# A change to a kernel

A Trainium2 kernel in raw Bass. Each change is traced through the code before it is run; then its result is given, and at the end why.

## The inputs

From the reference program:

~~~python
D_MODEL = 1024
BATCH = 1
SEQ = 128
DEPTH = 2
DEC_BATCH = 1
DEC_SEQ = 512
PAST_LEN = 128
GRID_W = 64
HEAD_DIM = 64
H_A = 4
H_B = 8
H_C = 8
KV_C = 2
NA_KH = 8
NA_KW = 16
ROPE_THETA = 10000.0
N_EXPERTS = 16
N_GROUPS = 4
EXPERTS_PER_GROUP = N_EXPERTS // N_GROUPS
TOP_K = 2
D_EXPERT = 256
Q_BLOCK = 128
N_BRANCH = 3
BRANCH_W = H_B * HEAD_DIM
LN_EPS = 1e-5
RMS_EPS = 1e-6
IN_SPLITS = (2 * H_A * HEAD_DIM, 2 * H_A * HEAD_DIM, H_A * 2 * HEAD_DIM,
             H_B * HEAD_DIM, H_B * HEAD_DIM, H_B * HEAD_DIM,
             H_C * HEAD_DIM, KV_C * HEAD_DIM, KV_C * HEAD_DIM)
V_PIECES = (2, 5, 8)
kernel_name = 'hybrid_diffusion_parallel_mixer_step'
~~~

The reference program's inputs, by name, type and shape:

~~~text
x_prompt: float32 [1, 128, 1024]
x_sample: float32 [1, 512, 1024]
c: float32 [1, 1024]
cache_a_k: float32 [1, 2, 128, 2, 4, 64]
cache_a_v: float32 [1, 2, 128, 4, 128]
cache_b_k: float32 [1, 2, 128, 8, 64]
cache_b_v: float32 [1, 2, 128, 8, 64]
cache_c_k: float32 [1, 2, 128, 2, 64]
cache_c_v: float32 [1, 2, 128, 2, 64]
c_ctx: float32 [1024]
w_mod: float32 [2, 1024, 6144]
b_mod: float32 [2, 6144]
w_in: float32 [2, 1024, 3840]
w_gate: float32 [2, 1024, 3072]
b_gate: float32 [2, 3072]
lam: float32 [2, 4, 64]
a_subln: float32 [2, 128]
rpb: float32 [2, 8, 15, 31]
c_qnorm: float32 [2, 64]
c_knorm: float32 [2, 64]
w_br: float32 [2, 3, 512, 1024]
w_o: float32 [2, 1024, 1024]
ln_g: float32 [2, 2, 1024]
ln_b: float32 [2, 2, 1024]
w_router: float32 [1024, 16]
router_bias: float32 [16]
moe_w1: float32 [2, 16, 1024, 256]
moe_w3: float32 [2, 16, 1024, 256]
moe_w2: float32 [2, 16, 256, 1024]
~~~

## The kernel

This version passes the check below. Parts that the changes do not touch are left out, as marked.

~~~python
import math
import numpy as np
import concourse.bass as bass
from concourse import mybir
from contextlib import ExitStack
D = 1024
KB = D // 128
DEPTH = 2
LAT = 4
NT = LAT + 1
CTX = LAT
TOK = NT * 128
LTOK = LAT * 128
HD = 64
NE = 16
DE = 256
GRID_W, ROWS, NA_KW = 64, 8, 16
GW = GRID_W // LAT
# ... lines 19 to 52 left out
MOE0 = WALL.index(("w1", 0))
# ... lines 54 to 59 stand in the diff
    order = []
# ... lines 61 to 77 left out
PRELOADED = 3
# ... lines 79 to 97 left out
def loads_by(layer, i):
    first = PRELOADED if layer else 0
# ... lines 100 to 104 left out
def stores(layer, e, n):
    return layer * len(range(n, NB, 2)) + len(range(n, e, 2))
# ... lines 107 to 124 left out
def build_kernel(nc, A, OUT):
    f32, bf16, u32, i32 = mybir.dt.float32, mybir.dt.bfloat16, mybir.dt.uint32, mybir.dt.int32
    ALU, ACT, AX = mybir.AluOpType, mybir.ActivationFunctionType, mybir.AxisListType
    ctx = ExitStack()
    def sb(name, shape):
        return ctx.enter_context(nc.sbuf_tensor(name, shape, f32))
    sems = []
    def sem(name):
        s = ctx.enter_context(nc.semaphore(name))
        sems.append(s)
        return s
    with ctx:
# ... lines 137 to 139 left out
        ident = sb("ident", [128, 128])
# ... lines 141 to 155 left out
        nlam = sb("nlam", [128, 1])
# ... lines 157 to 163 stand in the diff
        idx = ctx.enter_context(nc.sbuf_tensor("idx", [128, NE + 1], u32))
        yrow = ctx.enter_context(nc.sbuf_tensor("yrow", [128, 2, NT], u32))
        ovi = ctx.enter_context(nc.sbuf_tensor("ovi", [128, EXTRA + 1], i32))
        small_i = sb("small_i", [128, 2])
# ... lines 168 to 173 left out
        small = sb("small", [128, 64])
        R = sb("R", [128, 27136])
        def area(start, size):
            return R[:, start:start + size]
        QT = area(0, 2560).rearrange("p (b t) -> p b t", b=4)
        KT = area(2560, 3072).rearrange("p (s t) -> p s t", s=4)
        V = area(5632, 3072).rearrange("p (t e) -> p t e", t=6)
        P = area(8704, 2560).rearrange("p (s a k) -> p s a k", s=2, a=2)
        oT = area(11264, 2560).rearrange("p (b t) -> p b t", b=4)
        PT = area(13824, 1280).rearrange("p (a k) -> p a k", a=2)
        MB = area(15104, 2560).rearrange("p (s k) -> p s k", s=2)
# ... lines 185 to 198 left out
        lnst = area(26112, 16 * NT).rearrange("p (t a) -> p t a", t=NT)
# ... lines 200 to 208 left out
        ovq = area(12960, 6 * 64).rearrange("p (a c) -> p a c", a=6)
# ... lines 210 to 221 left out
        zf = zT[:].rearrange("p k t -> p (k t)")
        xg = zf[:, 0:3072].rearrange("p (s n) -> p s n", s=3)
        xgT = zf[:, 3072:5120].rearrange("p (s k t) -> p s k t", s=2, k=KB)
        ysb = area(0, 2048).rearrange("p (s n) -> p s n", s=2)
        he = area(2048, 512).rearrange("p (s m t) -> p s m t", s=2, m=2)
        sig = area(2560, 256).rearrange("p (m t) -> p m t", m=2)
        hot = area(10240, 640).bitcast(bf16).rearrange("p (s t n) -> p s t n", s=2, t=NT)
        slot_w = area(2816, NB * NE).rearrange("p (b e) -> p b e", b=NB)
# ... lines 230 to 240 stand in the diff
        score_all = ps[:, 0:4, :].rearrange("p b n -> p (b n)")
        pair_score = score_all[:, 0:1792].rearrange("p (a n) -> p a n", a=2)[:, :, 0:640]
# ... lines 243 to 248 stand in the diff
        ident_in, xt_in = sem("identity_loaded"), [sem(f"x_tile_loaded_{t}") for t in range(NT)]
# ... lines 250 to 253 left out
        count_in = sem("counting_loaded")
# ... lines 255 to 263 left out
        a_n, v_first = sem("normed_x_ready"), sem("x_centred")
# ... lines 265 to 270 left out
        v_chain = sem("dve_chain")
# ... lines 272 to 274 left out
        mrow_out = sem("mod_rows_stored")
# ... lines 276 to 281 stand in the diff
        pe_rank, pe_idx, pe_xg = sem("ranks_counted"), sem("slots_filled"), sem("tokens_transposed")
        v_h2, v_rt, v_hot, v_idx, v_nmr = sem("h2_ready"), sem("chosen_ready"), sem("slot_onehot_ready"), sem("slot_tokens_ready"), sem("mean_ready")
        v_yrow, v_ov = sem("output_rows_ready"), sem("extra_blocks_ready")
# ... lines 285 to 290 left out
        a_gsel, v_y = sem("latent_gate_taken"), sem("expert_output_kept")
# ... lines 292 to 295 left out
        v_lam, v_x = sem("lambda_dots"), sem("x_final")
# ... lines 297 to 303 left out
            def step(self, ins, s, wait=True):
                ins.then_inc(s, 1)
                self.n[s.num] = self.n.get(s.num, 0) + 1
                if wait:
                    self.eng.wait_ge(s, self.n[s.num])
# ... lines 309 to 340 left out
        def chunk_banks(c):
            br, kind, i, n = c
# ... lines 343 to 369 left out
        MB_ZERO = (256, 896)
# ... lines 371 to 384 left out
        def scale_power(pool, ch, t):
            pool.wait_ge(v_lnv, t + 1)
            ch.step(nc.gpsimd.tensor_tensor(lnst[:, t, 15:16], small[:, 32 + t:33 + t], half[:, 0:1], ALU.pow), g_rs)
# ... lines 388 to 396 left out
        def mod_columns(ch, src):
# ... lines 398 to 402 left out
            term = small[:, 40:56].rearrange("p (k v) -> p k v", v=2)
            gain, offset = (lncol[:, a, :].unsqueeze(2).to_broadcast([128, KB, 2]) for a in range(2))
            ch.step(nc.vector.tensor_tensor(term, scale, offset, ALU.mult), v_chain)
            ch.step(nc.vector.tensor_tensor(shift, shift, term, ALU.add), v_chain)
            ch.step(nc.vector.tensor_tensor(scale, scale, gain, ALU.mult), v_mod)
        y_all = A["y_rows"].rearrange("b p n -> (b p) n")
        def fetch_outputs(pool, t):
# ... lines 410 to 415 stand in the diff
            for t in range(4):
                fetch_outputs(pool, t)
            scale_power(pool, ch, 0)
            fetch_outputs(pool, 4)
            for t in range(1, NT):
                scale_power(pool, ch, t)
# ... lines 422 to 431 left out
        def keep_gated(ch, e, w, s):
            ch.step(nc.vector.scalar_tensor_tensor(ysb[:, e % 2, :], flat(4, 1024), w, gsel[e % 2], ALU.mult, ALU.mult), s)
# ... lines 434 to 441 left out
        for layer in range(DEPTH):
            pieces, n_pieces = STREAM[layer], len(STREAM[layer])
            last_layer = layer + 1 == DEPTH
            tail_slots = [slot_of(layer, i) for i in range(n_pieces - 3, n_pieces)]
            with nc.Block() as block:
                @block.sync
                def _(sp):
                    if layer == 0:
                        sp.dma_start(cs[:], A["cs"]).then_inc(cs_in, 16)
                        sp.dma_start(sel[:], A["sel"]).then_inc(sel_in, 16)
                    def slot_free(i):
                        j = held_by(layer, i)
                        if j is not None:
                            by_dve, count = taken_by(layer, j)
                            sp.wait_ge(v_freed if by_dve else freed, count)
                    def load(i, lay, at):
                        s = slot_of(layer, i)
                        sp.dma_start(ring[:, s, :], A["wall"][lay, at]).then_inc(full[s], 16)
                    if layer:
                        for t in range(NT):
                            sp.wait_ge(yt_in[t], 32)
                    for i in range(PRELOADED if layer else 0, n_pieces - 3):
                        slot_free(i)
                        lay, what = pieces[i]
                        load(i, lay, WALL.index(what))
                    sp.wait_ge(v_ov, 1)
                    first = sp.value_load(ovi[0:1, 0:1], min_val=0, max_val=3 * (NE - 1))
                    for n, i in enumerate(range(n_pieces - 3, n_pieces)):
                        slot_free(i)
                        load(i, layer, first + (MOE0 + n))
                    if last_layer:
                        sp.dma_start(rowsF[:], A["last_rows"]).then_inc(last_rows_in, 16)
                    if not last_layer:
                        for n in range(PRELOADED):
                            slot_free(n_pieces + n)
                            lay, what = STREAM[layer + 1][n]
                            load(n_pieces + n, lay, WALL.index(what))
                    last = n_pieces + (0 if last_layer else PRELOADED)
                    for i in range(last - SLOTS, last):
                        sp.wait_ge(full[slot_of(layer, i)], 16 * loads_by(layer, i))
                @block.gpsimd
                def _(pool):
                    ch = Chain(pool)
# ... lines 485 to 491 stand in the diff
                        pool.wait_ge(y_init, 16 * len(range(1, EXTRA, 4)))
                        fetch_and_scale(pool, ch, layer - 1)
                    def powers(dst, src):
                        ch.step(nc.gpsimd.tensor_tensor(dst, src, half[:, 0:dst.shape[1]], ALU.pow), g_sq)
                    def load_bias(b):
                        pool.dma_start(WB[:], A["bias"][layer, 2 * b:2 * b + 2].rearrange("s p r u -> p s r u")).then_inc(bias_in, 16)
# ... lines 498 to 507 left out
                    for br in range(3):
# ... lines 509 to 511 left out
                        elif layer:
                            for t in range(NT):
                                pool.wait_ge(a_n, t + 1)
                            pool.dma_start(A["x_state"].rearrange("t p n -> p t n"), x[:]).then_inc(x_out, 16)
                        pool.dma_start(KT[:, 0:ns, 640:768], A["cache_kT"][layer, br][:, 0:ns, :]).then_inc(cache_k_in, 16)
                        pool.dma_start(V[:, 5, 0:vw], A["cache_v"][layer, br][:, 0:vw]).then_inc(cache_v_in, 16)
                        if br == 1:
                            if layer == 0:
                                pool.wait_ge(consts_in, 16 * len(names))
# ... lines 521 to 526 stand in the diff
                        for c in CHUNKS[br]:
# ... lines 528 to 534 left out
                            if typ == "k" and turned(c):
                                pool.wait_ge(a_copy, AU.index(PU.index((br, c, units(c) - 1))) + 1)
                                pool.dma_start(OUT["bk"][layer].rearrange("p (b t) -> p b t", b=4), KT[:, :, LTOK:TOK]).then_inc(new_k_out, 16)
# ... lines 538 to 565 left out
                    pool.dma_start(rows[:], A["rows"][layer]).then_inc(rows_in, 16)
# ... lines 567 to 575 left out
                    if not last_layer:
                        pool.wait_ge(v_z, 3 * KB)
                        pool.dma_start(par[:], A["par"][layer + 1]).then_inc(next_par_in, 16)
# ... lines 579 to 581 left out
                    def gather(e, s):
                        pool.indirect_dma_start(out=xg[:, s, :], out_offset=None, in_=A["h_rows"],
                                                in_offset=bass.IndirectOffsetOnAxis(ap=idx[:, e:e + 1], axis=0)).then_inc(xg_in[s], 16)
                    pool.wait_ge(h_out[0], 16 * ((NT + 1) // 2))
                    pool.wait_ge(h_out[1], 16 * (NT // 2))
                    def gather_weights(e):
                        if e >= 3:
                            pool.wait_ge(v_y, e - 2)
                        pool.indirect_dma_start(out=slot_w[:, e, :], out_offset=None, in_=A["comb"],
                                                in_offset=bass.IndirectOffsetOnAxis(ap=idx[:, e:e + 1], axis=0)).then_inc(wg_in[e % 3], 16)
# ... lines 592 to 602 left out
                    for n in range(3):
                        pool.wait_ge(wg_in[n], 16 * len(range(n, NB, 3)))
# ... lines 605 to 608 left out
                    if layer == 0:
                        pool.wait_ge(count_in, 16)
# ... lines 611 to 615 left out
                    if not last_layer:
                        pool.wait_ge(next_par_in, 16)
# ... lines 618 to 624 stand in the diff
                    by_pe = [i for i in range(n_pieces) if not summed_by_dve(layer, i)]
                    def take(kind, j=0):
                        i = by_pe[piece[0] + j]
                        assert pieces[i][1][0] == kind, (pieces[i], kind)
# ... lines 629 to 988 left out
                    for t in range(NT):
                        last = nc.tensor.matmul(ps[:, 4, 256:256 + NE], ones[:], selbf[:, t, :], start=t == 0, stop=t == NT - 1)
                    last.then_inc(pe_rank, 1)
                    def fill_slots(e):
# ... lines 993 to 1000 stand in the diff
                        if e:
# ... lines 1002 to 1013 left out
                    def expert_out(e, w):
                        pe.wait_ge(v_he, e + 1)
                        if e:
                            pe.wait_ge(v_y, e)
# ... lines 1018 to 1025 left out
                    for e in range(NB):
# ... lines 1027 to 1040 left out
                        if e + 3 < NB:
# ... lines 1042 to 1047 stand in the diff
                    ch = Chain(act)
                    def gate_lambda():
                        act.wait_ge(v_lam, 2)
                        ch.step(nc.scalar.activation(small[:, 2:4], small[:, 0:2], ACT.Exp), a_lam)
# ... lines 1052 to 1061 left out
                    def store_mod(g):
                        for j in range(STRIPS):
                            q, half_row = divmod(STRIPS * (g - 1) + j, 2)
                            act.dma_start(A["mrows"][:, q, 512 * half_row:512 * half_row + 512], modraw[32 * j:32 * j + 2, :]).then_inc(mrow_out, 16)
                        n_stored[0] += 1
                    def modulate(t):
                        v = int(t == CTX)
                        for k in range(KB // 2 if layer else KB):
# ... lines 1070 to 1074 left out
                            ch.step(nc.scalar.activation(hT[:, k, 128 * t:128 * t + 128], src, ACT.Identity, scale=modcol[:, KB + k, v:v + 1],
                                                         bias=modcol[:, k, v:v + 1]), a_hT)
                    def norm_tile(t):
                        act.wait_ge(v_nmr, t + 1)
                        ch.step(nc.scalar.activation(x[:, t, :], x[:, t, :], ACT.Identity, scale=lnst[:, t, 15:16], bias=lnst[:, t, 14:15]), a_n)
                    if layer == 0:
                        act.dma_start(ident[:], A["ident"]).then_inc(ident_in, 16)
                        for t in range(NT):
                            act.dma_start(x[:, t, :], A["x"][t]).then_inc(xt_in[t], 16)
                        act.dma_start(par[:], A["par"][0]).then_inc(par_in, 16)
# ... lines 1085 to 1103 left out
                    def keep_unit(q):
                        br, c, t = PU[QU[q]]
                        act.wait_ge(pe_tp, q + 1)
                        nb = 2 if c == 7 else 4
# ... lines 1108 to 1112 left out
                    def project(br):
                        if br == 2:
                            act.wait_ge(new_k_out, 32)
                        for c in CHUNKS[br]:
                            for t in range(units(c)):
# ... lines 1118 to 1121 left out
                                if i in AU:
# ... lines 1123 to 1136 left out
                                    elif turned(c):
                                        b, part = divmod(t, 2)
                                        dst, src = (QT if c == 3 else KT)[:, b, 320 * part:320 * part + 320], ps[:, bank_of(i), 0:320]
# ... lines 1140 to 1179 left out
                    def exps(br, i):
# ... lines 1181 to 1188 left out
                        for a in range(2):
                            dst = P[:, i % 2, a, 0:w]
# ... lines 1191 to 1193 left out
                    def keep_probs(br, i, cs_):
                        for c in cs_:
# ... lines 1196 to 1198 left out
                            if i and br == 0:
                                dst, src = PT[:, 0, :], flat(3, 640)
                            else:
                                w = 512 if i == 0 or br == 2 else width(br, lat(i)[1])
                                dst, src = PT[:, c, 0:w], ps[:, 3 + c, 0:w]
                            ch.step(nc.scalar.copy(dst, src), a_pt)
                    def keep_out(u):
                        act.wait_ge(pe_at, u + 1)
                        src = ps[:, 3, :]
                        dst = oT[:, :, 512:640] if u == 0 else oT[:, u - 1, 0:512]
# ... lines 1209 to 1222 left out
                    for br in range(3):
# ... lines 1224 to 1230 left out
                        if layer == 0 and br == 0:
                            for lo in range(NE + 1, NE + EXTRA, 4):
                                n = min(4, NE + EXTRA - lo)
                                act.dma_start(A["y_rows"][lo:lo + n], A["x"][0:n]).then_inc(y_init, 16)
# ... lines 1235 to 1239 left out
                    def store_h2(t):
                        act.wait_ge(v_h2, t + 1)
                        act.dma_start(A["h_rows"][128 * t:128 * t + 128, :], h2[:, t % 2, :]).then_inc(h_out[t % 2], 16)
# ... lines 1243 to 1245 left out
                    for t in range(NT):
                        act.dma_start(x[:, t, :], (A["x_state"] if layer else A["x"])[t]).then_inc(xt_in[t], 16)
# ... lines 1248 to 1266 left out
                    def store_output(e):
                        act.wait_ge(v_y, e + 1)
                        act.dma_start(A["y_rows"][e], ysb[:, e % 2, :]).then_inc(y_out[e % 2], 16)
                    keep_tokens(0)
                    act.wait_ge(v_w, 1)
                    act.dma_start(A["comb"].rearrange("(t p) e -> p t e", p=128), route[:, 7]).then_inc(w_out, 16)
                    gates_ready = 2 + 10 + 2 + (2 if layer else 0)
# ... lines 1274 to 1287 stand in the diff
                    V_ = nc.vector
# ... lines 1289 to 1323 left out
                    if layer == 0:
# ... lines 1325 to 1337 left out
                        lambdas()
# ... lines 1339 to 1345 stand in the diff
                        lambdas()
                        for t in range(NT + 1):
                            if t:
                                negated_mean(t - 1)
                            if t < NT:
                                dve.wait_ge(yt_in[t], 32)
# ... lines 1352 to 1381 left out
                    def unit(i):
# ... lines 1383 to 1402 left out
                        if c == 6:
                            dst = tok[:, q % 2, :].rearrange("p (h d) -> p h d", d=HD)
                        else:
                            both = tok[:, q % 2, 0:256].rearrange("p (h a d) -> p h a d", h=2, a=2)
                            dst = both[:, :, 0, :]
# ... lines 1408 to 1441 left out
                    def next_partials(s):
                        k, v = divmod(s - 1, 2)
# ... lines 1444 to 1449 stand in the diff
                            ins = V_.tensor_scalar(next_acc[v], w, c, None, ALU.mult)
# ... lines 1451 to 1647 left out
                    def op2(dst, a, b, op):
                        ch.step(V_.tensor_tensor(dst, a, b, op), v_chain)
                    def wide(a, n):
                        return a.to_broadcast([128, NT, n])
                    turned_, selv, m_, val, gap, lost = (plane(k) for k in range(6))
# ... lines 1653 to 1677 left out
                    both, w_, rank1, rk1, er = (plane(k) for k in (6, 7, 8, 9, 11))
# ... lines 1679 to 1683 left out
                    def slot_onehot(e):
                        if e >= 2:
                            dve.wait_ge(pe_idx, e - 1)
                        if e == NE:
                            further_ranks(ch, 0)
                            ch.step(V_.tensor_tensor(hot[:, e % 2], route[:, 13, :, 0:1].to_broadcast([128, NT, 128]),
                                                     iota1[:].unsqueeze(1).to_broadcast([128, NT, 128]), ALU.is_equal), v_hot)
                            return
                        ch.step(V_.tensor_tensor(hot[:, e % 2], rk1[:, :, e:e + 1].to_broadcast([128, NT, 128]),
                                                 iota1[:].unsqueeze(1).to_broadcast([128, NT, 128]), ALU.is_equal), v_hot)
# ... lines 1694 to 1699 stand in the diff
                    slot_tokens(0)
# ... lines 1701 to 1711 left out
                    flag, pos, pos2, code = (ovq[:, k, :] for k in range(2, 6))
                    ch.step(V_.tensor_scalar(n_e, ps[:, 4, 256:256 + NE], 1.0, None, ALU.add), v_chain)
                    ch.step(V_.tensor_scalar(rank1, rank, 1.0, None, ALU.add), v_rank)
                    nb = BLOCKS - 1
# ... lines 1716 to 1729 left out
                    for k in range(2):
                        if k == 0:
                            ch.step(V_.tensor_scalar(c3, ebase[:, 1, :].unsqueeze(2).to_broadcast([128, NE, nb]), 3.0, None, ALU.mult), v_chain)
                        else:
                            op2(c3, thr[:, 0:nb].unsqueeze(1).to_broadcast([128, NE, nb]), thr[:, 0:nb].unsqueeze(1).to_broadcast([128, NE, nb]), ALU.max)
                            ch.step(V_.tensor_scalar(c3, c3, -1.0, None, ALU.add), v_chain)
# ... lines 1736 to 1749 stand in the diff
                    ch.step(V_.reduce_max(T[0][:, :, 1:2], val, axis=AX.X), v_chain)
                    op2(T[0][:, :, 0:1], T[0][:, :, 0:1], T[0][:, :, 1:2], ALU.subtract)
# ... lines 1752 to 1757 left out
                    def keep_output(e):
# ... lines 1759 to 1764 left out
                        if stores(layer, e, e % 2):
                            dve.wait_ge(y_out[e % 2], 16 * stores(layer, e, e % 2))
# ... lines 1767 to 1794 left out
            with nc.If(n_extra > 1):
                with nc.Fori(1, n_extra) as j:
                    with nc.Block() as block:
                        @block.sync
                        def _(sp):
                            first = sp.value_load(ovi[0:1, bass.ds(j, 1)], min_val=0, max_val=3 * (NE - 1))
                            for n, s in enumerate(tail_slots):
                                sp.dma_start(ring[:, s, :], A["wall"][layer, first + (MOE0 + n)]).then_inc(full[s], 16)
                            for s in tail_slots:
                                sp.wait_ge(full[s], 16)
                        @block.gpsimd
                        def _(pool):
                            pool.wait_ge(v_idx, 1)
                            pool.indirect_dma_start(out=xg[:, 0, :], out_offset=None, in_=A["h_rows"],
                                                    in_offset=bass.IndirectOffsetOnAxis(ap=idx[:, NE:NE + 1], axis=0)).then_inc(xg_in[0], 16)
                            pool.indirect_dma_start(out=slot_w[:, NE, :], out_offset=None, in_=A["comb"],
# ... lines 1811 to 1822 stand in the diff
                                last = nc.tensor.transpose(ps[:, 2 + k // 4, 128 * (k % 4):128 * (k % 4) + 128],
                                                           xg[:, 0, 128 * k:128 * k + 128], ident[:])
                            last.then_inc(pe_xg, 1)
                            pe.wait_ge(a_xg, 1)
                            for n, s in enumerate(tail_slots[0:2]):
                                pe.wait_ge(full[s], 16)
                                w = ring[:, s, :].rearrange("p (k n) -> p k n", k=KB)
                                for m in range(2):
                                    for k in range(KB):
                                        last = nc.tensor.matmul(ps[:, 0, 128 * (2 * n + m):128 * (2 * n + m) + 128], w[:, k, 128 * m:128 * m + 128],
                                                                xgT[:, 0, k, :], start=k == 0, stop=k == KB - 1)
                            last.then_inc(pe_h, 1)
                            pe.wait_ge(v_he, 1)
                            pe.wait_ge(full[tail_slots[2]], 16)
                            w = ring[:, tail_slots[2], :].rearrange("p (m n) -> p m n", m=2)
                            for n in range(2):
# ... lines 1839 to 1844 stand in the diff
                            nc.scalar.copy(xgT[:, 0].rearrange("p k t -> p (k t)"), flat(2, 1024)).then_inc(a_xg, 1)
                            act.wait_ge(pe_h, 1)
# ... lines 1847 to 1855 stand in the diff
                            further_ranks(ch, bass.ds(j, 1))
                            ch.step(nc.vector.tensor_tensor(hot[:, 0], route[:, 13, :, 0:1].to_broadcast([128, NT, 128]),
# ... lines 1858 to 1863 stand in the diff
                            dve.wait_ge(a_esg, 1)
                            bank = ps[:, 0, :].rearrange("p (j m t) -> p j m t", j=2, m=2)
                            ch.step(nc.vector.scalar_tensor_tensor(sig, sig, 1.0, bank[:, 0], ALU.add, ALU.mult), v_chain)
                            ch.step(nc.vector.scalar_tensor_tensor(he[:, 0], sig, 0.5, bank[:, 1], ALU.mult, ALU.mult), v_he)
                            dve.wait_ge(wg_in[0], 16)
                            extra_weight(ch)
# ... lines 1870 to 1877 stand in the diff
            def _(sp):
                for t in range(NT):
                    sp.wait_ge(v_x, t + 1)
                    sp.dma_start(OUT["y"][t], x[:, t, :]).then_inc(x_out, 16)
                sp.wait_ge(x_out, 16 * NT)
# ... lines 1883 to 1890 stand in the diff
                def squares(t):
                    act.wait_ge(v_nmr, t + 1)
                    ch.step(nc.scalar.activation(Y2[:, t, :], x[:, t, :], ACT.Square, bias=lnst[:, t, 14:15], accum_out=lnst[:, t, 13:14]), a_n)
                for t in range(NT):
                    squares(t)
            @block.vector
# ... lines 1897 to 1904 stand in the diff
                    ch.step(nc.vector.tensor_scalar(small[:, 32 + t:33 + t], lnst[:, t, 13:14], 1.0 / D, LN_EPS, ALU.mult, ALU.add), v_lnv)
                def centred(t):
                    ch.step(nc.vector.scalar_tensor_tensor(x[:, t, :], x[:, t, :], lnst[:, t, 14:15], rowsF[:, 0, :], ALU.add, ALU.mult), v_chain)
                def scaled(t):
                    dve.wait_ge(g_rs, t + 1)
                    ch.step(nc.vector.scalar_tensor_tensor(x[:, t, :], x[:, t, :], lnst[:, t, 15:16], rowsF[:, 1, :], ALU.mult, ALU.add), v_x)
                dve.wait_ge(last_rows_in, 16)
                summed(0)
                for t in range(NT):
                    if t == 0:
                        summed(1)
                    variance(t)
                    centred(t)
                    if t + 2 < NT:
                        summed(t + 2)
                    scaled(t)
# ... lines 1921 to 1932 left out
    return (np.ascontiguousarray(a.transpose(1, 0, 2).astype(np.float32)) for a in (c, s))
# ... lines 1934 to 1947 left out
def lay_out(i):
    f = np.float32
    L = DEPTH
# ... lines 1951 to 1966 left out
    a["rbias"] = np.broadcast_to(i["router_bias"], (128, NE))
# ... lines 1968 to 1978 stand in the diff
        return w.reshape(-1, 128, n1 - n0).transpose(1, 0, 2).reshape(128, -1)
    wall = np.empty((L, len(WALL), 128, PIECE), f)
# ... lines 1981 to 2036 left out
    for b in range(4):
        for m in range(2):
            lo = 64 * m
# ... lines 2040 to 2049 left out
    bias = np.empty((L, 8, ROWS, GW, ROWS, 3 * GW), f)
# ... lines 2051 to 2055 left out
def kernel(**inputs):
    import concourse.bacc as bacc
    from concourse.bass_utils import run_bass_kernel_spmd
    arrays = {"in_" + k: v for k, v in lay_out({k: np.asarray(v) for k, v in inputs.items()}).items()}
    f32 = mybir.dt.float32
    nc = bacc.Bacc("TRN2", target_bir_lowering=False, num_devices=1)
# ... lines 2062 to 2068 stand in the diff
              "bv": (DEPTH, 128, 512), "ck": (DEPTH, 128, 128), "cv": (DEPTH, 128, 128)}
    OUT = {k: nc.dram_tensor("out_" + k, s, f32, kind="ExternalOutput").ap() for k, s in shapes.items()}
    build_kernel(nc, A, OUT)
# ... lines 2072 to 2079 left out
~~~

## The check

Each version is built for the chip and then run in the instruction-level simulator with its race detector on. The run must end, and the outputs must be finite and agree with the reference within bounds. A version can fail by a data race, a semaphore race, a deadlock, NaN or inf, wrong values, a read of memory that it has not written, or a refusal by the build. The simulator fills memory that was never written with NaN and refuses most reads of bytes that still belong to an earlier tile.

## Change 1, to the kernel above

~~~diff
--- before.py
+++ after.py
@@ -54,6 +54,9 @@
 BLOCKS = TOK // 128
 EXTRA = (2 * TOK - 1) // 128
 NB = NE + 1
+ZERO_ROW = (NE + EXTRA) * 128
+UNFILLED = 4096.0
+EARLY = 2
 def mods_behind(n):
     return [(g, k) for g in (1, 2) for k in range(sum(MOD_ORDER[g - 1][:n]), sum(MOD_ORDER[g - 1][:n + 1]))]
 def stream(layer):
@@ -157,7 +160,7 @@
         modcol = sb("modcol", [128, 16, 2])
         lt = ctx.enter_context(nc.sbuf_tensor("lt", [128, 128], bf16))
         ones = ctx.enter_context(nc.sbuf_tensor("ones", [128, 128], bf16))
-        tokid = ctx.enter_context(nc.sbuf_tensor("tokid", [128, NT, 2], bf16))
+        tokid = ctx.enter_context(nc.sbuf_tensor("tokid", [128, NT, 3], bf16))
         selbf = ctx.enter_context(nc.sbuf_tensor("selbf", [128, NT, NE], bf16))
         iota1 = sb("iota1", [128, 128])
         ebase = sb("ebase", [128, 2, NE])
@@ -230,11 +233,16 @@
         extra_w = area(2816 + NB * NE, NE + 1)
         in_ctx = area(2816 + NB * NE + 32, 2 * NB).rearrange("p (v b) -> p v b", v=2)
         gsel = [area(4096, 1024), area(17920, 1024)]
+        own_tokens = area(3200, TOK).rearrange("p (t n) -> p t n", t=NT)
+        further_tokens = area(17920, TOK).rearrange("p (t n) -> p t n", t=NT)
+        last_second = [area(8192, 1024), area(9216, 1024), area(13824, 1024), area(14848, 1024), zf[:, 2048:3072]]
         Y2 = area(8704, 5120).rearrange("p (t n) -> p t n", t=NT)
         ps = ctx.enter_context(nc.psum_tensor("ps", [128, 8, 512], f32))
         rowsF = area(24064, 2048).rearrange("p (a n) -> p a n", a=2)
         def raw_logits(t):
             return ps[:, 5, 128:128 + NE] if t == CTX else ps[:, 4, NE * t:NE * t + NE]
+        def end_banks(t):
+            return (0, 6) if t % 2 else (1, 7)
         def flat(bank, n):
             return ps[:, bank:bank + 2, :].rearrange("p b n -> p (b n)")[:, 0:n]
         sg = [zT[:], SG, SG]
@@ -243,6 +251,8 @@
         bank_score = score_all.rearrange("p (a n) -> p a n", a=2)[:, :, 0:512]
         y_init = ctx.enter_context(nc.semaphore("output_rows_filled"))
         y_out = [ctx.enter_context(nc.semaphore(f"expert_outputs_stored_{n}")) for n in range(2)]
+        y1_last = [ctx.enter_context(nc.semaphore(f"first_outputs_added_{t}")) for t in range(NT)]
+        y2_last = [ctx.enter_context(nc.semaphore(f"second_outputs_gathered_{t}")) for t in range(NT)]
         last_rows_in = ctx.enter_context(nc.semaphore("last_rows_loaded"))
         full = [sem(f"piece_loaded_{s}") for s in range(SLOTS)]
         freed, v_freed = sem("pieces_used_by_pe"), sem("pieces_used_by_dve")
@@ -276,6 +286,8 @@
         g1_in, g_in, g2_in = sem("first_gate_loaded"), sem("modulation_rows_loaded"), sem("second_gate_loaded")
         h_out = [sem("expert_inputs_stored_0"), sem("expert_inputs_stored_1")]
         extra_out = sem("extra_outputs_stored")
+        zero_out, v_own = sem("zero_row_stored"), sem("block_tokens_ready")
+        pe_end, pe_more, v_more = sem("outputs_summed_by_pe"), sem("further_outputs_summed"), sem("further_outputs_added")
         xg_in = [sem(f"tokens_gathered_{s}") for s in range(3)]
         yt_in = [sem(f"outputs_gathered_{t}") for t in range(NT)]
         a_xg, a_ln = sem("expert_input_kept"), sem("x_scaled")
@@ -410,6 +422,17 @@
             first, second = (bass.IndirectOffsetOnAxis(ap=yrow[:, k, t:t + 1], axis=0) for k in range(2))
             pool.indirect_dma_start(out=x[:, t, :], out_offset=None, in_=y_all, in_offset=first, compute_op=ALU.add).then_inc(yt_in[t], 16)
             pool.indirect_dma_start(out=Y2[:, t, :], out_offset=None, in_=y_all, in_offset=second).then_inc(yt_in[t], 16)
+        def fetch_last(pool, t):
+            first, second = (bass.IndirectOffsetOnAxis(ap=yrow[:, k, t:t + 1], axis=0) for k in range(2))
+            pool.indirect_dma_start(out=last_second[t], out_offset=None, in_=y_all, in_offset=second).then_inc(y2_last[t], 16)
+            pool.indirect_dma_start(out=x[:, t, :], out_offset=None, in_=y_all, in_offset=first, compute_op=ALU.add).then_inc(y1_last[t], 16)
+        def block_tokens(ch, dst):
+            ch.step(nc.vector.tensor_scalar(small_i[:, 1:2], ps[:, 6, 2:3], UNFILLED, 1.0 - UNFILLED, ALU.mult, ALU.add), v_chain)
+            ch.step(nc.vector.tensor_tensor(small_i[:, 1:2], small_i[:, 1:2], small_i[:, 0:1], ALU.add), v_chain)
+            ch.step(nc.vector.tensor_scalar(small[:, 56:56 + NT], iota1[:, 0:NT], -128.0, 128.0, ALU.mult, ALU.add), v_chain)
+            ch.step(nc.vector.tensor_tensor(small[:, 56:56 + NT], small[:, 56:56 + NT], small_i[:, 1:2].to_broadcast([128, NT]), ALU.add), v_chain)
+            ch.step(nc.vector.tensor_tensor(dst, small[:, 56:56 + NT].unsqueeze(2).to_broadcast([128, NT, 128]),
+                                            iota1[:].unsqueeze(1).to_broadcast([128, NT, 128]), ALU.is_equal), v_own)
         def fetch_and_scale(pool, ch, layer):
             for n in range(2):
                 pool.wait_ge(y_out[n], 16 * stores(layer, NB, n))
@@ -485,7 +508,7 @@
                     if layer == 0:
                         ch.step(nc.gpsimd.memset(half[:], -0.5), g_half)
                         pool.wait_ge(pe_mod, 1)
-                        pool.dma_start(zf[:, 0:256 + 2 * NT], A["counting"]).then_inc(count_in, 16)
+                        pool.dma_start(zf[:, 0:256 + 3 * NT], A["counting"]).then_inc(count_in, 16)
                         for n, t in names:
                             pool.dma_start(t[:], A[n]).then_inc(consts_in, 16)
                     else:
@@ -521,6 +544,9 @@
                             load_bias(0)
                             for lo in MB_ZERO:
                                 ch.step(nc.gpsimd.memset(MB[:, :, lo:lo + 128], 0.0), g_zero)
+                            if layer == 0:
+                                zero_row = y_all[ZERO_ROW:ZERO_ROW + 1, :].rearrange("r (p n) -> (r p) n", p=8)
+                                pool.dma_start(zero_row, MB[0:8, 0, MB_ZERO[0]:MB_ZERO[0] + 128]).then_inc(zero_out, 16)
                             for g in range(LAT):
                                 masked_bias(0, g)
                             load_bias(1)
@@ -618,7 +644,16 @@
                     pool.wait_ge(g2_in, 32)
                     for s in range(3):
                         pool.wait_ge(xg_in[s], 16 * len(range(s, NB, 3)))
+                    if layer == 0:
+                        pool.wait_ge(zero_out, 16)
                     pool.dma_reset(all_sems)
+                    if last_layer:
+                        for n in range(2):
+                            pool.wait_ge(y_out[n], 16 * stores(layer, NE, n))
+                        pool.wait_ge(v_x, NT)
+                        pool.wait_ge(v_yrow, 2)
+                        for t in range(EARLY):
+                            fetch_last(pool, t)
                 @block.tensor
                 def _(pe):
                     piece, owed, waited = [0], [0], set()
@@ -993,8 +1028,9 @@
                         pe.wait_ge(v_hot, e + 1)
                         if e:
                             pe.wait_ge(v_idx, e)
+                        w = 3 if e == NE else 2
                         for t in range(NT):
-                            last = nc.tensor.matmul(ps[:, 6, 0:2], hot[:, e % 2, t, :], tokid[:, t, :], start=t == 0, stop=t == NT - 1)
+                            last = nc.tensor.matmul(ps[:, 6, 0:w], hot[:, e % 2, t, :], tokid[:, t, 0:w], start=t == 0, stop=t == NT - 1)
                         last.then_inc(pe_idx, 1)
                     def transpose_tokens(e):
                         pe.wait_ge(xg_in[e % 3], 16 * (e // 3 + 1))
@@ -1042,6 +1078,12 @@
                             fill_slots(e + 3)
                     expert_out(NB - 1, take("w2"))
                     used(1)
+                    if last_layer:
+                        pe.wait_ge(v_own, 1)
+                        pe.wait_ge(v_y, NB)
+                        for n in range(2):
+                            nc.tensor.matmul(ps[:, end_banks(0)[n], :], own_tokens[:, 0, :], ysb[:, NE % 2, 512 * n:512 * n + 512],
+                                             start=True, stop=False, skip_group_check=True)
                     assert piece[0] == len(by_pe)
                 @block.scalar
                 def _(act):
@@ -1274,14 +1316,15 @@
                     for e in range(NB):
                         if e + 1 < NB:
                             keep_tokens(e + 1)
+                        if e:
+                            store_output(e - 1)
                         act.wait_ge(pe_h, e + 1)
                         if e:
                             act.wait_ge(v_he, e)
                         ch.step(nc.scalar.activation(sig.rearrange("p m t -> p (m t)"), ps[:, e % 2, 0:256], ACT.Tanh, scale=0.5), a_esg)
-                        if e:
-                            store_output(e - 1)
                         slot_gate(act, ch, e, gates_ready)
-                    store_output(NB - 1)
+                    if not last_layer:
+                        store_output(NB - 1)
                 @block.vector
                 def _(dve):
                     ch = Chain(dve)
@@ -1339,7 +1382,7 @@
                         dve.wait_ge(count_in, 16)
                         ch.step(V_.tensor_copy(lt[:], zf[:, 0:128]), v_chain)
                         ch.step(V_.tensor_copy(ones[:], zf[:, 128:256]), v_chain)
-                        ch.step(V_.tensor_copy(tokid[:].rearrange("p t k -> p (t k)"), zf[:, 256:256 + 2 * NT]), v_chain)
+                        ch.step(V_.tensor_copy(tokid[:].rearrange("p t k -> p (t k)"), zf[:, 256:256 + 3 * NT]), v_chain)
                         dve.wait_ge(consts_in, 16 * len(names))
                         ch.step(V_.tensor_scalar(rbias[:], rbias[:], 0.5, None, ALU.add), v_chain)
                     else:
@@ -1444,6 +1487,7 @@
                         i = pieces.index((layer + 1, ("mod", 0, k)))
                         if s == 1:
                             dve.wait_ge(new_k_out, 16 * 3)
+                            dve.wait_ge(zero_out, 16)
                         dve.wait_ge(full[slot_of(layer, i)], 16 * loads_by(layer, i))
                         w, c = ring[:, slot_of(layer, i), :], cs[:, k, v:v + 1]
                         if k == 0:
@@ -1694,6 +1738,8 @@
                     def slot_tokens(e):
                         dve.wait_ge(pe_idx, e + 1)
                         ch.step(V_.reduce_sum(small_i[:, 0:1], ps[:, 6, 0:2], axis=AX.X), v_chain)
+                        if e == NE and last_layer:
+                            block_tokens(ch, own_tokens)
                         ch.step(V_.tensor_copy(idx[:, e:e + 1], small_i[:, 0:1]), v_idx)
                         context_flags(ch, e)
                     slot_onehot(0)
@@ -1736,14 +1782,18 @@
                         op2(t1, t0, code.unsqueeze(1).to_broadcast([128, EXTRA, 64]), ALU.mult)
                         ch.step(V_.reduce_sum(ovf[:, k, 0:EXTRA].unsqueeze(2), t1, axis=AX.X), v_chain)
                     ch.step(V_.tensor_copy(ovi[:], ovf[:, 0]), v_ov)
-                    delta = ovq[:, 5, 0:NE]
-                    of1 = [v.rearrange("p (e b) -> p e b", b=nb)[:, :, 0] for v in (a, flag)]
-                    op2(delta, of1[0], of1[1], ALU.subtract)
-                    op2(delta, delta, ebase[:, 1, :], ALU.subtract)
-                    ch.step(V_.tensor_scalar(delta, delta, float(NE - 1), 128.0, ALU.add, ALU.mult), v_chain)
                     op2(er, rank1, ebase[:, 0, :].unsqueeze(1).to_broadcast([128, NT, NE]), ALU.add)
                     ch.step(V_.tensor_scalar(rank1, rank1, 128.0, None, ALU.is_gt), v_chain)
-                    op2(rank1, rank1, delta.unsqueeze(1).to_broadcast([128, NT, NE]), ALU.mult)
+                    if last_layer:
+                        ch.step(V_.tensor_scalar(val, er, -1.0, float(ZERO_ROW), ALU.mult, ALU.add), v_chain)
+                        op2(rank1, rank1, val, ALU.mult)
+                    else:
+                        delta = ovq[:, 5, 0:NE]
+                        of1 = [v.rearrange("p (e b) -> p e b", b=nb)[:, :, 0] for v in (a, flag)]
+                        op2(delta, of1[0], of1[1], ALU.subtract)
+                        op2(delta, delta, ebase[:, 1, :], ALU.subtract)
+                        ch.step(V_.tensor_scalar(delta, delta, float(NE - 1), 128.0, ALU.add, ALU.mult), v_chain)
+                        op2(rank1, rank1, delta.unsqueeze(1).to_broadcast([128, NT, NE]), ALU.mult)
                     op2(er, er, rank1, ALU.add)
                     op2(val, er, both, ALU.mult)
                     ch.step(V_.reduce_sum(T[0][:, :, 0:1], val, axis=AX.X), v_chain)
@@ -1811,12 +1861,16 @@
                                                     in_offset=bass.IndirectOffsetOnAxis(ap=idx[:, NE:NE + 1], axis=0)).then_inc(wg_in[0], 16)
                             pool.wait_ge(xg_in[0], 16)
                             pool.wait_ge(wg_in[0], 16)
+                            if last_layer:
+                                for t in range(EARLY):
+                                    pool.wait_ge(y1_last[t], 16)
+                                    pool.wait_ge(y2_last[t], 16)
                             pool.dma_reset(all_sems)
                         @block.tensor
                         def _(pe):
                             pe.wait_ge(v_hot, 1)
                             for t in range(NT):
-                                last = nc.tensor.matmul(ps[:, 6, 0:2], hot[:, 0, t, :], tokid[:, t, :], start=t == 0, stop=t == NT - 1)
+                                last = nc.tensor.matmul(ps[:, 6, 0:3], hot[:, 0, t, :], tokid[:, t, :], start=t == 0, stop=t == NT - 1)
                             last.then_inc(pe_idx, 1)
                             pe.wait_ge(xg_in[0], 16)
                             for k in range(KB):
@@ -1839,6 +1893,15 @@
                                 for m in range(2):
                                     last = nc.tensor.matmul(ps[:, 4 + n, :], he[:, 0, m, :], w[:, m, 512 * n:512 * n + 512], start=m == 0, stop=m == 1)
                             last.then_inc(pe_e, 1)
+                            if last_layer:
+                                pe.wait_ge(v_own, 1)
+                                pe.wait_ge(v_y, 1)
+                                for t in range(NT):
+                                    if t:
+                                        pe.wait_ge(v_more, t)
+                                    for n in range(2):
+                                        last = nc.tensor.matmul(ps[:, 2 + n, :], further_tokens[:, t, :], ysb[:, 1, 512 * n:512 * n + 512], start=True, stop=True)
+                                    last.then_inc(pe_more, 1)
                         @block.scalar
                         def _(act):
                             act.wait_ge(pe_xg, 1)
@@ -1847,9 +1910,10 @@
                             nc.scalar.activation(sig.rearrange("p m t -> p (m t)"), ps[:, 0, 0:256], ACT.Tanh, scale=0.5).then_inc(a_esg, 1)
                             act.wait_ge(v_G, 1)
                             nc.scalar.activation(gsel[NE % 2], G2[:, 0, :], ACT.Copy, scale=in_ctx[:, 1, NE:NE + 1]).then_inc(a_gsel, 1)
-                            act.wait_ge(v_y, 1)
-                            act.dma_start(A["y_rows"][NE + j], ysb[:, 0, :]).then_inc(extra_out, 16)
-                            act.wait_ge(extra_out, 16)
+                            if not last_layer:
+                                act.wait_ge(v_y, 1)
+                                act.dma_start(A["y_rows"][NE + j], ysb[:, 0, :]).then_inc(extra_out, 16)
+                                act.wait_ge(extra_out, 16)
                         @block.vector
                         def _(dve):
                             ch = Chain(dve)
@@ -1858,6 +1922,8 @@
                                                             iota1[:].unsqueeze(1).to_broadcast([128, NT, 128]), ALU.is_equal), v_hot)
                             dve.wait_ge(pe_idx, 1)
                             ch.step(nc.vector.reduce_sum(small_i[:, 0:1], ps[:, 6, 0:2], axis=AX.X), v_chain)
+                            if last_layer:
+                                block_tokens(ch, further_tokens)
                             ch.step(nc.vector.tensor_copy(idx[:, NE:NE + 1], small_i[:, 0:1]), v_idx)
                             for v, op in enumerate((ALU.is_ge, ALU.is_lt)):
                                 ch.step(nc.vector.tensor_scalar(in_ctx[:, v, NE:NE + 1], small_i[:, 0:1], float(LTOK), None, op), (v_chain, v_G)[v])
@@ -1870,8 +1936,17 @@
                             dve.wait_ge(a_gsel, 1)
                             slot_gates(ch, NE)
                             dve.wait_ge(pe_e, 1)
-                            dve.wait_ge(y_out[NE % 2], 16 * stores(layer, NB, NE % 2))
-                            keep_gated(ch, NE, extra_w[:, NE:NE + 1], v_y)
+                            if last_layer:
+                                dve.wait_ge(y_out[1], 16 * stores(layer, NE, 1))
+                                ch.step(nc.vector.scalar_tensor_tensor(ysb[:, 1, :], flat(4, 1024), extra_w[:, NE:NE + 1], gsel[NE % 2], ALU.mult, ALU.mult), v_y)
+                                for t in range(NT):
+                                    dve.wait_ge(pe_more, t + 1)
+                                    if t < EARLY:
+                                        dve.wait_ge(y1_last[t], 16)
+                                    ch.step(nc.vector.tensor_tensor(x[:, t, :], x[:, t, :], flat(2, 1024), ALU.add), v_more)
+                            else:
+                                dve.wait_ge(y_out[NE % 2], 16 * stores(layer, NB, NE % 2))
+                                keep_gated(ch, NE, extra_w[:, NE:NE + 1], v_y)
                     nc.all_engine_barrier(sems_to_clear=all_sems)
         with nc.Block() as block:
             @block.sync
@@ -1883,8 +1958,27 @@
             @block.gpsimd
             def _(pool):
                 ch = Chain(pool)
-                fetch_and_scale(pool, ch, DEPTH - 1)
+                for t in range(EARLY, NT):
+                    if t == NT - 1:
+                        scale_power(pool, ch, 0)
+                    fetch_last(pool, t)
+                for t in range(1, NT):
+                    scale_power(pool, ch, t)
                 pool.dma_reset(all_sems)
+            @block.tensor
+            def _(pe):
+                for t in range(NT):
+                    if t >= 2:
+                        pe.wait_ge(v_nmr, t - 1)
+                    if t:
+                        for n in range(2):
+                            nc.tensor.matmul(ps[:, end_banks(t)[n], :], own_tokens[:, t, :], ysb[:, NE % 2, 512 * n:512 * n + 512],
+                                             start=True, stop=False, skip_group_check=True)
+                    pe.wait_ge(y2_last[t], 16)
+                    for n in range(2):
+                        last = nc.tensor.matmul(ps[:, end_banks(t)[n], :], ident[:], last_second[t][:, 512 * n:512 * n + 512],
+                                                start=False, stop=True, skip_group_check=True)
+                    last.then_inc(pe_end, 1)
             @block.scalar
             def _(act):
                 ch = Chain(act)
@@ -1897,8 +1991,11 @@
             def _(dve):
                 ch = Chain(dve)
                 def summed(t):
-                    dve.wait_ge(yt_in[t], 32)
-                    ch.step(nc.vector.scalar_tensor_tensor(x[:, t, :], x[:, t, :], 1.0, Y2[:, t, :], ALU.mult, ALU.add, accum_out=lnst[:, t, 12:13]), v_chain)
+                    dve.wait_ge(y1_last[t], 16)
+                    dve.wait_ge(pe_end, t + 1)
+                    lo, hi = end_banks(t)
+                    rows_t = x[:, t, :].rearrange("p (n c) -> p n c", n=2)
+                    ch.step(nc.vector.scalar_tensor_tensor(rows_t, rows_t, 1.0, ps[:, lo:hi + 1:hi - lo, :], ALU.mult, ALU.add, accum_out=lnst[:, t, 12:13]), v_chain)
                     ch.step(nc.vector.tensor_scalar(lnst[:, t, 14:15], lnst[:, t, 12:13], -1.0 / D, None, ALU.mult), v_nmr)
                 def variance(t):
                     dve.wait_ge(a_n, t + 1)
@@ -1968,11 +2065,11 @@
     a["tie"] = np.broadcast_to(np.where(np.arange(4)[None, :] < np.arange(4)[:, None], 0.0, TIE).astype(f).reshape(16), (128, 16))
     a["iota1"] = np.broadcast_to(np.arange(1, 129).astype(f), (128, 128))
     a["ebase"] = np.broadcast_to(np.stack([np.arange(NE) * 128 - 1, np.arange(NE)]).astype(f), (128, 2, NE))
-    counting = np.ones((128, 256 + 2 * NT), f)
+    counting = np.ones((128, 256 + 3 * NT), f)
     counting[:, 0:128] = np.arange(128)[:, None] < np.arange(128)[None]
     for t in range(NT):
-        counting[:, 256 + 2 * t] = np.arange(128)
-        counting[:, 257 + 2 * t] = 128 * t
+        counting[:, 256 + 3 * t] = np.arange(128)
+        counting[:, 257 + 3 * t] = 128 * t
     a["counting"] = counting
     def kparts(w, n0, n1):
         w = w[:, n0:n1]
@@ -2062,7 +2159,7 @@
     A = {k[3:]: nc.dram_tensor(k, v.shape, f32, kind="ExternalInput").ap() for k, v in arrays.items()}
     A["x_state"] = nc.dram_tensor("x_state", (NT, 128, D), f32, kind="Internal").ap()
     A["h_rows"] = nc.dram_tensor("h_rows", (TOK, D), f32, kind="Internal").ap()
-    A["y_rows"] = nc.dram_tensor("y_rows", (NE + EXTRA, 128, D), f32, kind="Internal").ap()
+    A["y_rows"] = nc.dram_tensor("y_rows", (NE + EXTRA + 1, 128, D), f32, kind="Internal").ap()
     A["comb"] = nc.dram_tensor("comb", (TOK, NE), f32, kind="Internal").ap()
     A["mrows"] = nc.dram_tensor("mrows", (2, 4, D), f32, kind="Internal").ap()
     shapes = {"y": (NT, 128, D), "ak": (DEPTH, 128, 512), "av": (DEPTH, 128, 512), "bk": (DEPTH, 128, 512),
~~~

### Trace

1. Hunks in order.
- Constants `ZERO_ROW`, `UNFILLED`, `EARLY`. `tokid` grows to 3 columns.
- New views of `R`: `own_tokens` 3200–3840, `further_tokens` 17920–18560. `last_second` takes 8192–9216, 9216–10240, 13824–14848, 14848–15872 and `zf` 2048–3072. `end_banks` gives banks (1,7) or (0,6).
- Semaphores `y1_last`, `y2_last` sit outside `sems`. `zero_out`, `v_own`, `pe_end`, `pe_more`, `v_more` sit inside.
- `fetch_last` and `block_tokens` are new helpers.
- Pool loads wider counting, stores a zero row from `MB`, and issues two early fetches after `dma_reset`.
- PE widens the slot matmul to 3 columns for block NE, and opens sums in banks 1 and 7 at the end of the last layer.
- ACT moves `store_output(e - 1)` earlier and drops the last store in the last layer.
- DVE loads wider `tokid`, waits `zero_out`, calls `block_tokens`, and forms rows with `ZERO_ROW` in the last layer.
- The extra-block loop adds its outputs through PE into `x` in the last layer.
- The final block gains a PE program; Pool and `summed` change.
- The host widens counting; `y_rows` gains a block.

2. Does the zero row hold zeros at the right index? `EXTRA` is 1279 // 128 = 9, so `ZERO_ROW` = 25·128 = 3200, and 26 blocks give rows 0–3327. The view [1,1024] as [8,128] matches `MB[0:8, 0, 256:384]`. The memset goes through `ch.step`, which waits on `g_zero` first. Pool waits `zero_out` 16 before the layer barrier, so the row has landed long before the last gather. In layer 0, `dve.wait_ge(zero_out, 16)` guards the DVE reuse in `next_partials`. Other writers of `MB` are left out.

3. Are the store counts consistent? `NB` = 17. In layer 1, `stores(1, 16, 0)` = 9 + 8 = 17 and `stores(1, 16, 1)` = 8 + 8 = 16. ACT's loop with e = 1..16 stores blocks 0..15: eight per parity, on top of layer 0's 9 and 8. Pool's waits are met exactly by all of them. ACT's earlier store waits `v_y` ≥ e before the Tanh of e. DVE's output for e−1 needs that block's own Tanh and gate, issued one trip earlier, while `pe_h` for e comes from PE. The printed waits show no cycle, though `expert_out` order is partly left out.

4. Is the row arithmetic right? `er` = e·128 + rank. Where rank + 1 > 128, `val` = 3200 − er is added, giving 3200. Two overflowing choices give sum 6400, max 3200, first 3200; one choice overflowing gives max 3200 and the other as the remainder. Gathers therefore touch only blocks 0–15 and the zero row, all written.

5. Is the token one-hot right? A filled slot has count 1, so 4096 + 1 − 4096 = 1, plus id, gives id + 1. The next op subtracts 128t, since iota 1 gives −128 + 128 = 0. Equality with 1..128 selects n = id − 128t. An unfilled slot gives −4095, and −4095 − 128t never matches. Column 2 of each `tokid` triple stays 1 from `np.ones`; columns 0 and 1 are set at 256 + 3t and 257 + 3t. `small` 56–60 fits in 64 columns.

6. Do the open sums in banks 1 and 7 survive the extra-block loop? That loop's printed PE writes use banks 6, 2–3, 0 and 4–5. The Trainium skill's PSUM page says that a starting matmul clears bits only in its own bank and quadrants, so banks 1 and 7 keep theirs, and `start=False` in the final block adds. `pe.wait_ge(v_y, NB)` puts DVE's reads before the first write; bank 7's earlier users are left out.

7. Is the extra-block addition ordered? `ysb[:, 1, :]` waits `y_out[1]` 256, the store of block 15. `ysb[:, 0, :]` keeps block NE. PE writes banks 2–3 for t only after `v_more` ≥ t, and DVE reads after `pe_more` ≥ t + 1. `gsel[1]` shares bytes with `further_tokens`, but this loop uses `gsel[0]`. For t = 0, 1 DVE waits `y1_last[t]` before touching `x`; for t ≥ 2 no fetch is out yet. Pool waits both early pairs before its reset. These close.

8. PE in the final block: t = 0 reads `last_second[0]` after `y2_last[0]`, then increments `pe_end` to 1. t = 1 has no `v_nmr` wait, writes banks 0 and 6, then reads `last_second[1]`, then makes `pe_end` 2. t = 2 waits `v_nmr` 1, so banks 1 and 7 have been read by `summed(0)`; t = 4 waits 3. The bank reuse is safe. `ps[:, lo:hi + 1:hi - lo, :]` is banks 1 and 7 (step 6) or 0 and 6, both two entries, a single PSUM tensor input beside `x`.

9. Does anything else write the `last_second` bytes in this block? The unchanged `squares(t)` writes `Y2[:, t, :]`, and `Y2 = area(8704, 5120)`. So `squares(0)` writes 8704–9728, `squares(1)` 9728–10752, and `squares(4)` ends at 13824. Slot 0 is 8192–9216 and slot 1 is 9216–10240. Slots 2 and 3 start at 13824, clear of `Y2`; slot 4 is in `zf`.

10. `squares(0)` against slot 0, columns 8704–9216: it waits `v_nmr` 1, after `summed(0)`, after `pe_end` 1, after PE's read. Ordered. `squares(1)` against slot 1, columns 9728–10240: it waits `v_nmr` 2, after `pe_end` 2. Ordered.

11. `squares(0)` against slot 1, columns 9216–9728: ACT's only wait is `act.wait_ge(v_nmr, t + 1)`, here 1. DVE makes that 1 at the end of `summed(0)`, which waited `y1_last[0]` and `pe_end` 1. PE reads slot 1 only after incrementing `pe_end` to 1. Does any other wait bring ACT behind `pe_end` 2? The printed ACT program is just the chain and the loop over `squares`; DVE's `summed(1)` comes after the increment that releases ACT. Nothing orders this write with PE's read at t = 1.

12. Could it be harmless by time? After `pe_end` 1, PE still does two own-token matmuls of 512 columns, then two identity matmuls reading slot 1. Meanwhile DVE does one 1024-column add and one small op, then ACT starts. Those spans are of similar length, so overlap is plausible.

13. Remaining: Pool's final `dma_reset` follows `scale_power(4)`, which needs `v_lnv` 5, hence `a_n` 5, `v_nmr` 5, `pe_end` 5 and all fetches; that closes.

14. Weighing: the overlap at 9216–9728 between ACT's write of `Y2[:, 0, :]` and PE's read of `last_second[1]` exists on every schedule and no semaphore path joins the two. Wrong values from it depend on timing, so the race report is expected first. The forecast is a data race in the final block.

Verdict before the run: it fails with a data race (chance of passing: 6 in 100).

### Result

The version failed with a data race.

~~~text
RaceCondition: Single-core race (core 0)
WRITE(R) without proper synchronization with prior op READ(R) which is PE instruction #6173, but this WRITE is only synchronized with PE instructions through #6170.
Prior Instruction I-16908 :  PE Matmult wait:S[second_outputs_gathered_1]>=16 out=[dt.float32@ps_set:[[4096, 128], [1, 512]]] in=[dt.float32@R_set+9216:[[27136, 128], [1, 512]], dt.float32@ident_set:[[128, 128], [1, 128]]] start_tensor_calc=False stop_tensor_calc=True tile_size=(128, 128) tile_position=(0, 0) 
Current Instruction I-16931 : ACT Activation wait:S[mean_ready]>=1 out=[dt.float32@R_set+8704:[[27136, 128], [1, 1024]], dt.float32@R_set+26125:[[27136, 128], [1, 1]]] in=[dt.float32@R_set+18944:[[27136, 128], [1, 1024]], dt.float32@R_set+26126:[[27136, 128], [1, 1]], 1, 0] func=ActivationFunctionType.Square  update:S[normed_x_ready]++1
~~~

## Trying a fix

Step 11 found it. ACT's `squares(0)` write at R 8704, 1024 columns, follows `mean_ready` 1, hence PE only through #6170; #6173 still reads slot 1 at 9216. Writing each square into its own `last_second[t]`, already read before `v_nmr` t + 1, needs no new wait.

~~~diff
--- before.py
+++ after.py
@@ -1985,5 +1985,5 @@
                 def squares(t):
                     act.wait_ge(v_nmr, t + 1)
-                    ch.step(nc.scalar.activation(Y2[:, t, :], x[:, t, :], ACT.Square, bias=lnst[:, t, 14:15], accum_out=lnst[:, t, 13:14]), a_n)
+                    ch.step(nc.scalar.activation(last_second[t], x[:, t, :], ACT.Square, bias=lnst[:, t, 14:15], accum_out=lnst[:, t, 13:14]), a_n)
                 for t in range(NT):
                     squares(t)
~~~

`squares(t)` waits for `v_nmr` t + 1, DVE's `summed(t)` waited for `pe_end` t + 1, and PE counted that after both reads of slot t. The five slots are disjoint, so no square meets a later gather or read. Each slot has the 1024 columns needed, and no semaphore count changes. The remaining risk is a fault hidden behind this race, such as one in later tiles or left-out lines; passing is likely. Chance of passing: 85 in 100.

The patched version passed the check.

The run confirms that the race is gone in the simulator; the patched version was not run on a chip. The patch cures the fault: each square lands in a slot whose reads are already ordered before it. It adds no wait and gives up no early fetch or other part of the change. The printed lines show no other place to mend. The only hunk was tested alone.

## Why change 1 failed

The rule that decides the case is on the Trainium skill's overview page: engines run in parallel, and unsynchronised access to the same memory is a real hazard.

In the older kernel `summed(t)` itself read `Y2[:, t, :]` before raising `v_nmr`, so the same Square write came after the only read.

A chip could be harmed: squares written before PE reads would enter tile 1's sum.

The trace in hindsight. The verdict before the run was right. Steps 9 and 11 decided it and hold.

Step 12's "similar length" is an estimate without figures; nothing settles it, and the finding does not need it.

In the patched version `squares(0)` writes slot 0 and `squares(1)` writes slot 1 only after PE has waited for the early gather into slot 1 and read it.

Steps 2, 3 and 6 rested partly on left-out lines. The failing run settles only the reported pair; the passing run agrees with what those steps conclude on the zero row, the counts and the open sums, in the simulator only. The printed results do not show that the open sums were tested across the extra-block loop.

To carry over. When a change places new buffers in a shared area, intersect their ranges with every other read and write of that area that may happen while they are in use, for every pair of loop indices. Where two ranges meet and one access is a write, find what orders the two. A wait that orders tile t's write after tile t's read says nothing of tile t + 1's.
